# A change to a kernel

A Trainium2 kernel in Tile. Each change is traced through the code before it is run; then its result is given, and at the end why.

## The inputs

From the reference program:

~~~python
D_MODEL = 1024
BATCH = 1
SEQ = 1024
DEPTH = 1
HEAD_DIM = 64
ATTN_HEADS_PER_GROUP = 8
DILATED_GROUPS = ((128, 1), (512, 4), (2048, 16))
N_GROUPS = 3
ATTN_WIDTH = ATTN_HEADS_PER_GROUP * HEAD_DIM
N_ATTN_HEADS = N_GROUPS * ATTN_HEADS_PER_GROUP
QBLOCK = 128
N_BUCKETS = 32
MAX_DISTANCE = 2048
RWKV_HEADS = 8
RWKV_HEAD_SIZE = 64
RWKV_WIDTH = RWKV_HEADS * RWKV_HEAD_SIZE
DECAY_LORA = 64
AAA_LORA = 64
GN_EPS = 64e-5
RMS_EPS = 1e-6
QKV_COLS = 3 * N_GROUPS * ATTN_WIDTH
OFF_ATTN_GATE = QKV_COLS
OFF_RWKV = OFF_ATTN_GATE + ATTN_WIDTH
RWKV_SHIFT_COLS = 3 * RWKV_WIDTH + DECAY_LORA + AAA_LORA
OFF_RWKV_GATE = OFF_RWKV + RWKV_SHIFT_COLS
OFF_MERGE = OFF_RWKV_GATE + RWKV_WIDTH
IN_COLS = OFF_MERGE + 2 * D_MODEL
kernel_name = "hybrid_dilated_attn_rwkv7_gated_merge"
_drawn_inputs = setup_inputs
def setup_inputs(seed: int = 0) -> dict:
    key = jax.random.key(seed)
    ks = jax.random.split(key, 20)
    f32 = jnp.float32
    nrm = lambda k, shape: jax.random.normal(k, shape, f32)
    L = DEPTH
    return {
        "x": nrm(ks[0], (BATCH, SEQ, D_MODEL)),
        "pre_norm_gain": 1.0 + 0.05 * nrm(ks[1], (L, D_MODEL)),
        "w_in": nrm(ks[2], (L, D_MODEL, IN_COLS)) * D_MODEL ** -0.5,
        "rel_bias": 0.5 * nrm(ks[3], (N_BUCKETS, N_ATTN_HEADS)),
        "rwkv_shift_mix": jax.random.uniform(ks[4], (L, RWKV_SHIFT_COLS), f32),
        "rwkv_w0": jax.random.uniform(ks[5], (L, RWKV_WIDTH), f32, -6.0, 1.0),
        "rwkv_w_up": nrm(ks[6], (L, DECAY_LORA, RWKV_WIDTH)) * 0.5 * DECAY_LORA ** -0.5,
        "rwkv_a0": 0.5 * nrm(ks[7], (L, RWKV_WIDTH)),
        "rwkv_a_up": nrm(ks[8], (L, AAA_LORA, RWKV_WIDTH)) * 0.5 * AAA_LORA ** -0.5,
        "rwkv_k_k": 0.85 + 0.05 * nrm(ks[9], (L, RWKV_WIDTH)),
        "rwkv_k_a": 1.0 + 0.05 * nrm(ks[10], (L, RWKV_WIDTH)),
        "rwkv_r_k": 0.1 * nrm(ks[11], (L, RWKV_HEADS, RWKV_HEAD_SIZE)),
        "rwkv_ln_w": 1.0 + 0.05 * nrm(ks[12], (L, RWKV_WIDTH)),
        "rwkv_ln_b": 0.01 * nrm(ks[13], (L, RWKV_WIDTH)),
        "w_up_attn": nrm(ks[14], (L, ATTN_WIDTH, D_MODEL)) * ATTN_WIDTH ** -0.5,
        "w_up_rwkv": nrm(ks[15], (L, RWKV_WIDTH, D_MODEL)) * RWKV_WIDTH ** -0.5,
        "w_out": nrm(ks[16], (L, D_MODEL, D_MODEL)) * D_MODEL ** -0.5,
        "post_norm_gain": 1.0 + 0.05 * nrm(ks[17], (L, D_MODEL)),
    }
def setup_inputs(seed=0):
    import zlib
    import numpy as np
    out = dict(_drawn_inputs(seed))
    spreads = {}
    factors = {'rwkv_w_up': 3.391, 'rwkv_ln_b': 8.0}
    for name, (base, spread) in spreads.items():
        noise = np.random.default_rng([zlib.crc32(name.encode()), seed]).standard_normal(out[name].shape)
        drawn = base * np.exp(spread * noise) if base else spread * noise
        out[name] = __import__('jax').numpy.asarray(drawn.astype(out[name].dtype))
    for name, factor in factors.items():
        out[name] = (out[name] * factor).astype(out[name].dtype)
    return out
~~~

## The kernel

This version passes the check below. Parts that the changes do not touch are left out, as marked.

~~~python
import math
from contextlib import ExitStack
import concourse.bass as bass
import concourse.tile as tile
from concourse import mybir
from concourse.masks import make_identity
from concourse._compat import with_exitstack
F32 = mybir.dt.float32
F32R = mybir.dt.float32r
AF = mybir.ActivationFunctionType
ALU = mybir.AluOpType
PSUM = bass.MemoryType.PSUM
DRAM = bass.MemoryType.DRAM
P = 128
S = 1024
D = 1024
KT = 8
HD = 64
NH = 8
NPAIR = 4
AW = 512
RW = 512
OFF_Z = 4608
OFF_R = 5120
OFF_WA = OFF_R + 3 * RW
OFF_ZR = 6784
OFF_GA = 7296
OFF_GB = 8320
RMS_EPS = 1e-6
GN_EPS = 64e-5
C = 32
NC_ALL = S // C
SEG = 128
NSEG = S // SEG
HALF = 512
CPS = SEG // C
KAPPA = math.exp(-0.5)
NEG = -1.0e30
GROUPS = ((128, 1), (512, 4), (2048, 16))
# ... lines 40 to 53 left out
UNITS, L_COLS = attention_units()
GROUP_COLS = [sum(u[3] for u in UNITS if u[0] == g) for g in range(3)]
GROUP_BASE = [0, GROUP_COLS[0], GROUP_COLS[0] + GROUP_COLS[1]]
def constant_tables():
# ... lines 58 to 60 left out
    for g, (window, dil) in enumerate(GROUPS):
# ... lines 62 to 68 left out
        fill[0, g, 255 - rel] = 0.0
    i = np.arange(P)[:, None] % 64
    t = np.arange(64)[None, :]
    src, dst = i % 32, t % 32
    gmask = (np.where(t < 32, src < dst, src <= dst) * np.where(i < 32, -1.0, 1.0)).astype(np.float32)
    sel = np.zeros((2, 4, 4, 2, HD), np.float32)
    for h in range(2):
        for r in range(4):
            sel[h, r, r, h] = 1.0
    return dict(onehot=onehot.reshape(32, 1152), fill=fill.reshape(1, 1152), gmask=gmask, sel=sel.reshape(8, 512))
class Kernel:
    def __init__(self, ctx, tc, args):
        self.tc, self.nc, self.ctx, self.a = tc, tc.nc, ctx, args
        self.hi_on_dve = False
    def load_split(self, src, kt, col0):
        nc = self.nc
        out = []
        for k0 in range(0, kt, 4):
            st = self.wst.tile([P, 4, P], F32, name="wstage", tag="wstage")
            nc.sync.dma_start(st, src[k0 * P:(k0 + 4) * P, col0:col0 + P].rearrange("(k p) c -> p k c", p=P))
            hi = self.whl.tile([P, 4, P], F32R, name="whi", tag="whi")
            lo = self.whl.tile([P, 4, P], F32R, name="wlo", tag="wlo")
            self.split(st, hi, lo)
            out += [(hi[:, k], lo[:, k]) for k in range(4)]
        return out
    def split(self, x, hi, lo):
        if self.hi_on_dve:
            self.nc.vector.tensor_copy(hi, x)
        else:
            self.nc.scalar.copy(hi, x)
        self.nc.gpsimd.tensor_tensor(lo, x, hi.bitcast(F32), ALU.subtract)
    def proj(self, col0, evac):
        nc = self.nc
        w = self.load_split(self.w_in, KT, col0)
        for half in range(2):
            ps = self.acc.tile([P, 512], F32, name="acc", tag="acc")
            hh, hl = self.hT[half]
            for k, (hi, lo) in enumerate(w):
                nc.tensor.matmul(ps, hi, hh[:, k], start=k == 0, stop=False)
                nc.tensor.matmul(ps, hi, hl[:, k], start=False, stop=False)
                nc.tensor.matmul(ps, lo, hh[:, k], start=False, stop=k == KT - 1)
            evac(half, ps)
    def proj_span(self, col0, span, evac):
        nc = self.nc
        w = self.load_split(self.w_in, KT, col0)
        ps = self.acc.tile([P, 512], F32, name="acc", tag="acc")
        part = lambda half, lo, k: self.hT[half][lo][:, k].rearrange("p (r i) -> p r i", i=64)[
            :, :, 32 * span:32 * span + 32]
        for k, (hi, lo) in enumerate(w):
            for j, (wt, x) in enumerate(((hi, 0), (hi, 1), (lo, 0))):
                for half in range(2):
                    nc.tensor.matmul(ps[:, half * 256:half * 256 + 256], wt, part(half, x, k),
                                     start=k == 0 and j == 0 and half == 0, stop=k == KT - 1 and j == 2,
                                     skip_group_check=True)
        evac(ps)
    def nat(self, t, half):
        return t.rearrange("p (i r) -> p r i", r=16)[:, 8 * half:8 * half + 8]
    def gview(self, t, g, half):
        if g == 0:
            return self.nat(t, half)
        if g == 1:
            return t.rearrange("p (r i c) -> p c r i", r=4, c=4)[:, 2 * half:2 * half + 2]
        return t[:, 512 * half:512 * half + 512]
    def pview(self, ps, g):
        if g == 0:
            return ps.rearrange("p (r i) -> p r i", i=64)
        if g == 1:
            return ps.rearrange("p (c r i) -> p c r i", c=2, r=4)
        return ps
    def start(self):
        nc, tc, ctx, a = self.nc, self.tc, self.ctx, self.a
        pool = lambda **k: ctx.enter_context(tc.tile_pool(**k))
# ... lines 141 to 144 left out
        self.dram = pool(name="dram", bufs=1, space=DRAM)
        self.hstack = ExitStack()
        self.hpool = self.hstack.enter_context(tc.tile_pool(name="hT", bufs=1, side="right"))
        self.w_in = a["w_in"][0]
        self.ident = cst.tile([P, P], F32, name="ident")
        make_identity(nc, self.ident)
        self.eps = cst.tile([P, 3], F32, name="eps")
# ... lines 152 to 154 left out
        self.gain = cst.tile([P, KT], F32, name="gain")
# ... lines 156 to 158 left out
        with tc.tile_pool(name="xin", bufs=1) as xin, tc.tile_pool(name="xps", bufs=4, space=PSUM) as xps:
            for half in range(2):
                hh = self.hpool.tile([P, KT, 512], F32R, name=f"hh{half}")
                hl = self.hpool.tile([P, KT, 512], F32R, name=f"hl{half}")
                self.hT.append((hh, hl))
                xs = []
                for j in range(4):
                    t = half * 4 + j
                    x = xin.tile([P, D], F32, name="x", tag="x", bufs=5)
                    nc.sync.dma_start(x[0:64], xr[2 * t])
                    nc.sync.dma_start(x[64:128], xr[2 * t + 1])
                    sq = xin.tile([P, D], F32, name="sq", tag="sq", bufs=2)
                    st = xin.tile([P, 2], F32, name="st", tag="st", bufs=4)
# ... lines 172 to 174 left out
                    xn = xin.tile([P, D], F32, name="xn", tag="xn", bufs=5)
                    nc.vector.tensor_scalar(xn, x, st[:, 0:1], None, ALU.mult)
                    xs.append(xn)
                for k in range(KT):
                    ps = xps.tile([P, 512], F32, name="xT", tag="xT")
# ... lines 180 to 184 left out
    def bias_table(self):
        nc, tc, a = self.nc, self.tc, self.a
        self.bias_d = self.dram.tile([24, P, 384], F32, name="bias_d")
        with tc.tile_pool(name="bs", bufs=1) as bs, tc.tile_pool(name="bps", bufs=2, space=PSUM) as bps:
            oh = bs.tile([32, 1152], F32, name="oh")
            nc.sync.dma_start(oh, a["onehot"])
            rb = bs.tile([32, 24], F32, name="rb")
            nc.sync.dma_start(rb, a["rel_bias"])
            fl = bs.tile([24, 1152], F32, name="fl")
            nc.sync.dma_start(fl, bass.AP(tensor=a["fill"].tensor, offset=a["fill"].offset, ap=[[0, 24], [1, 1152]]))
            bsb = bs.tile([24, 1152], F32, name="bsb")
            for g in range(3):
                ps = bps.tile([P, 512], F32, name="pb", tag="pb")
# ... lines 198 to 203 left out
    def rwkv(self):
        nc, tc, a, cst = self.nc, self.tc, self.a, self.cst
        self.orw_d = self.dram.tile([NPAIR, P, S], F32, name="orw_d")
        self.szr_d = self.dram.tile([NPAIR, P, S], F32, name="szr_d")
        self.ga_d = self.dram.tile([KT, P, S], F32, name="ga_d")
        self.tb_d = self.dram.tile([KT, P, S], F32, name="tb_d")
        with ExitStack() as ctx:
            pool = lambda **k: ctx.enter_context(tc.tile_pool(**k))
# ... lines 212 to 216 left out
            vecs = rc.tile([P, 45], F32, name="vecs")
            used = [0]
            def cols(name, n):
                t = vecs[:, used[0]:used[0] + n]
                used[0] += n
                if name is None:
                    return t
                src = a[name]
                if len(src.shape) == 3:
                    src = src.rearrange("o h n -> o (h n)")
                nc.sync.dma_start(t, src.rearrange("o (k p) -> p (o k)", p=P))
                return t
# ... lines 229 to 236 left out
            self.sgn = rc.tile([P, 1], F32, name="sgn")
            nc.vector.memset(self.sgn, 1.0)
            nc.vector.memset(self.sgn[0:32], -1.0)
            nc.vector.memset(self.sgn[64:96], -1.0)
            self.k_a1 = cols(None, 4)
            for t in (self.w0, self.a0, self.k_a):
                nc.vector.tensor_scalar(t, t, 0.5, None, ALU.mult)
            nc.vector.tensor_scalar(self.k_a1, self.k_a, -1.0, 1.0, ALU.mult, ALU.add)
            self.waup = rc.tile([P, RW], F32, name="waup")
            nc.sync.dma_start(self.waup[0:64], a["rwkv_w_up"][0])
            nc.sync.dma_start(self.waup[64:128], a["rwkv_a_up"][0])
            self.gmask = rc.tile([P, 64], F32, name="gmask")
            nc.sync.dma_start(self.gmask, a["gmask"])
            self.blk = rc.tile([P, P], F32, name="blk")
            nc.vector.memset(self.blk, 0.0)
            nc.vector.memset(self.blk[0:64, 0:64], 1.0)
            nc.vector.memset(self.blk[64:128, 64:128], 1.0)
            self.blk_rk = rc.tile([P, NPAIR, P], F32, name="blk_rk")
            for p in range(NPAIR):
                nc.vector.tensor_scalar(self.blk_rk[:, p], self.blk, self.r_k[:, p:p + 1], None, ALU.mult)
            self.carry = rc.tile([P, 3, NPAIR, 1], F32, name="carry")
            self.smask = rc.tile([P, NPAIR * SEG], F32, name="smask")
# ... lines 259 to 261 left out
            for i in range(2):
                g = rc.tile([P, NPAIR, CPS, 3, C], F32, name=f"gt{i}")
                t = rc.tile([P, NPAIR, CPS, 2, C], F32, name=f"tt{i}")
                nc.vector.memset(g[:, :, :, 1], 0.0)
                nc.gpsimd.memset(t, 0.0)
                for r0 in (32, 96):
                    eye = self.ident[r0:r0 + C, None, None, r0:r0 + C].to_broadcast([C, NPAIR, CPS, C])
                    nc.vector.tensor_copy(g[r0:r0 + C, :, :, 1], eye)
                    nc.vector.tensor_copy(t[r0:r0 + C, :, :, 1], eye)
                v = rc.tile([P, NPAIR, CPS, 2 * C], F32, name=f"vt{i}")
                nc.gpsimd.memset(v[:, :, :, 0:C], 0.0)
                self.vt.append(v)
                self.gt.append(g)
                self.tt.append(t)
            self.st = rc.tile([P, NPAIR, HD], F32, name="state0")
            nc.vector.memset(self.st, 0.0)
            self.wa = rc.tile([P, S], F32, name="wa")
            raw = self.rw.tile([P, NPAIR, 1 + HALF], F32, name="raw0", tag="raw0")
            raw = raw.rearrange("p a t -> p (a t)")[:, 0:1 + S]
            nc.vector.memset(raw[:, 0:1], 0.0)
            self.proj(OFF_WA, lambda half, ps: nc.scalar.copy(self.nat(raw[:, 1:], half), self.pview(ps, 0)))
            for t0 in range(0, S, 512):
                d = self.t_("q").rearrange("p a t -> p (a t)")
                nc.gpsimd.tensor_tensor(d, raw[:, t0:t0 + 512], raw[:, t0 + 1:t0 + 513], ALU.subtract)
                nc.vector.scalar_tensor_tensor(self.wa[:, t0:t0 + 512], d, self.mix[:, 12:13],
                                               raw[:, t0 + 1:t0 + 513], ALU.mult, ALU.add)
            nc.scalar.activation(self.wa[0:64], self.wa[0:64], AF.Tanh)
            self.raws = {}
            for f in self.span_chunks(0):
                f()
            ready = [self.rwkv_prep(0), self.rwkv_prep(1)]
            fill = self.z_chunks() + [lambda d=d: self.gate(d, 1, self.rw) for d in range(KT)]
            done = 0
            for i in range(NSEG):
                with tc.high_priority():
                    steps = self.rwkv_chain(ready[i])
                if i + 2 < NSEG:
                    ready.append(self.rwkv_prep(i + 2))
                self.rwkv_post(ready[i])
                if i == 1:
                    now = self.span_chunks(1)
                else:
                    end = 5 if i == 0 else 5 + (len(fill) - 5) * (i - 1) // (NSEG - 2)
                    now, done = fill[done:end], end
                for j, f in enumerate(now):
                    if i == 0:
                        f()
                    else:
                        with tc.issue_after(steps[j * CPS // len(now)]):
                            f()
        self.gate_b_up()
    def gate(self, d, g, pool):
        nc = self.nc
        def evac(half, ps):
            t = pool.tile([P, 512], F32, name="tb", tag="zt")
            if g:
                nc.scalar.activation(t, ps, AF.Tanh, scale=0.5)
            else:
                nc.vector.tensor_copy(t, ps)
            nc.sync.dma_start((self.ga_d, self.tb_d)[g][d, :, half * 512:half * 512 + 512], t)
        self.proj((OFF_GA, OFF_GB)[g] + d * P, evac)
    def span_chunks(self, span):
        nc = self.nc
        self.raws[span] = []
        def chunk(p, i):
            if p == 0:
                raw = self.rw.tile([P, NPAIR, 1 + HALF], F32, name=f"raw{i}", tag=f"raw{i}")
                if span == 0:
                    nc.vector.memset(raw[:, :, 0:1], 0.0)
                else:
                    nc.vector.tensor_copy(raw[:, :, 0:1], self.carry[:, i])
                self.raws[span].append(raw)
            raw = self.raws[span][i]
            self.proj_span(OFF_R + i * RW + p * P, span,
                           lambda ps: nc.scalar.copy(raw[:, p, 1:].rearrange("p (i r) -> p r i", r=16),
                                                     ps.rearrange("p (r i) -> p r i", i=32)))
            if span == 0 and p == NPAIR - 1:
                nc.vector.tensor_copy(self.carry[:, i], raw[:, :, HALF:])
        return [lambda p=p, i=i: chunk(p, i) for i in range(3) for p in range(NPAIR)]
    def z_chunks(self):
        nc = self.nc
        def chunk(hp):
            def evac(half, ps):
                t = self.rw.tile([P, 512], F32, name="zt", tag="zt")
                nc.scalar.activation(t, ps, AF.Tanh, scale=0.5)
                nc.vector.scalar_tensor_tensor(t, t, 1.0, ps, ALU.add, ALU.mult)
                nc.sync.dma_start(self.szr_d[hp, :, half * 512:half * 512 + 512], t)
            self.proj(OFF_ZR + hp * P, evac)
        return [lambda hp=hp: chunk(hp) for hp in range(NPAIR)]
    def t_(self, tag, bufs=1):
        return self.rw.tile([P, NPAIR, SEG], F32, name=tag, tag=tag, bufs=bufs)
    def rwkv_prep(self, s):
        nc = self.nc
        span, t0 = divmod(s * SEG, HALF)
        col = lambda t, p: t[:, p:p + 1]
        pairs = range(NPAIR)
        r, k = self.t_("r"), self.t_("k")
        v = self.vt[s % 2]
        vv = v[:, :, :, C:]
        ch3 = lambda t: t.rearrange("p (c t) -> p c t", t=C)
        for raw, dst, m0 in zip(self.raws[span], (r, k, None), (0, 4, 8)):
            d = self.t_("cm")
            nc.gpsimd.tensor_tensor(d, raw[:, :, t0:t0 + SEG], raw[:, :, t0 + 1:t0 + 1 + SEG], ALU.subtract)
            for p in pairs:
                o = ch3(dst[:, p]) if dst is not None else vv[:, p]
                nc.vector.scalar_tensor_tensor(o, ch3(d[:, p]), self.mix[:, m0 + p:m0 + p + 1],
                                               ch3(raw[:, p, t0 + 1:t0 + 1 + SEG]), ALU.mult, ALU.add)
        sig, aa = self.t_("sig"), self.t_("aa")
        for lo, dst, b0 in ((0, sig, self.w0), (64, aa, self.a0)):
            ps = self.ps_g.tile([P, NPAIR, SEG], F32, name="pg", tag="pg")
            for p in pairs:
                nc.tensor.matmul(ps[:, p], self.waup[lo:lo + 64, p * P:(p + 1) * P],
                                 self.wa[lo:lo + 64, s * SEG:(s + 1) * SEG], start=True, stop=True)
            for p in pairs:
                nc.scalar.activation(dst[:, p], ps[:, p], AF.Tanh, bias=col(b0, p), scale=0.5)
        flat = lambda t: t.rearrange("p a t -> p (a t)")
        v4 = lambda t: t.rearrange("p a (c t) -> p a c t", t=C)
        c, cm = self.t_("c"), self.t_("cm")
        nc.vector.tensor_scalar(sig, sig, 1.0, None, ALU.add)
        nc.vector.tensor_tensor_scan(flat(c), self.smask, flat(sig), 0.0, ALU.mult, ALU.add)
        nc.gpsimd.tensor_tensor(cm, c, sig, ALU.subtract)
        q = self.t_("q")
        kk = self.t_("kk")
        for p in pairs:
            nc.scalar.activation(kk[:, p], k[:, p], AF.Copy, scale=col(self.k_k, p))
        nc.scalar.activation(q, kk, AF.Square)
        ps = self.ps_g.tile([P, NPAIR, SEG], F32, name="pg", tag="pg")
        nc.tensor.matmul(flat(ps), self.blk, flat(q), start=True, stop=True)
        rn = self.t_("rn")
        nc.scalar.activation(rn, ps, AF.Sqrt, bias=self.eps[:, 2:3])
        nc.vector.tensor_scalar(rn, rn, 1e-12, None, ALU.max)
        self.recip(flat(rn))
        nc.gpsimd.tensor_tensor(kk, kk, rn, ALU.mult)
        ew, ewm, ei = self.t_("q"), cm, self.t_("sig")
        wc = self.rw.tile([P, NPAIR, CPS, 1], F32, name="wc", tag="wc", bufs=2)
        nc.scalar.activation(ew, c, AF.Exp, scale=-0.5 * KAPPA)
        nc.scalar.activation(ewm, cm, AF.Exp, scale=-0.5 * KAPPA)
        nc.scalar.activation(ei, c, AF.Exp, scale=0.5 * KAPPA)
        nc.vector.tensor_copy(wc, v4(ew)[:, :, :, C - 1:C])
        ar = self.rw.tile([P, NPAIR, CPS, 2 * C], F32, name="ar", tag="ar", bufs=2)
        bk = self.rw.tile([P, NPAIR, CPS, 2 * C], F32, name="bk", tag="bk")
        nc.gpsimd.tensor_tensor(ar[:, :, :, 0:C], v4(kk), v4(ewm), ALU.mult)
        nc.gpsimd.tensor_tensor(ar[:, :, :, C:], v4(r), v4(ew), ALU.mult)
        nc.vector.scalar_tensor_tensor(kk, aa, 1.0, kk, ALU.add, ALU.mult)
        nc.vector.scalar_tensor_tensor(bk[:, :, :, 0:C], v4(kk), 0.5, v4(ei), ALU.mult, ALU.mult)
        for p in pairs:
            nc.scalar.activation(aa[:, p], aa[:, p], AF.Identity, bias=col(self.k_a1, p), scale=col(self.k_a, p))
        nc.gpsimd.tensor_tensor(k, k, aa, ALU.mult)
        nc.gpsimd.tensor_tensor(bk[:, :, :, C:], v4(k), v4(ei), ALU.mult)
        bw = []
        for p0, tag in ((0, "kk"), (2, "aa")):
            t = self.rw.tile([P, 2, CPS, 2 * C], F32, name="bw", tag=tag)
            nc.gpsimd.tensor_tensor(t, bk[:, p0:p0 + 2], wc[:, p0:p0 + 2].to_broadcast([P, 2, CPS, 2 * C]), ALU.mult)
            bw.append(t)
        gt, tt = self.gt[s % 2], self.tt[s % 2]
        bkt = self.rw.tile([P, NPAIR, CPS, HD], F32, name="bkt", tag="bkt", bufs=2)
        uv = self.rw.tile([P, NPAIR, CPS, HD], F32, name="uv", tag="uv", bufs=2)
        halves = (slice(0, 64), slice(64, 128))
        nh = NH * CPS
        tin_d = self.dram.tile([nh, C, C], F32, name=f"tin_d{s}")
        gm = self.gmask.rearrange("p (b t) -> p b t", t=C)[:, None].to_broadcast([P, 2 * CPS, 2, C])
        for p0 in (0, 2):
            ps = self.ps_g.tile([P, 2, CPS, 2 * C], F32, name="pg", tag="pg")
            for p in range(2):
                for ch in range(CPS):
                    for h in halves:
                        nc.tensor.matmul(ps[h, p, ch], bk[h, p0 + p, ch], ar[h, p0 + p, ch], start=True, stop=True)
            nc.vector.tensor_tensor(gt[:, p0:p0 + 2].rearrange("p a c b t -> p (a c) b t")[:, :, 0:3:2],
                                    ps.rearrange("p a c (b t) -> p (a c) b t", t=C), gm, ALU.mult)
        for h in range(2):
# ... lines 432 to 434 left out
        for src, dst in ((bw, bkt), ((v[:, 0:2], v[:, 2:4]), uv)):
            for p0 in (0, 2):
                ps = self.ps_g.tile([P, 2, CPS // 2, 2, HD], F32, name="pg", tag="pg")
                for p in range(2):
                    for j in range(CPS // 2):
                        nc.tensor.transpose(ps[:, p, j].rearrange("p h c -> p (h c)"),
                                            src[p0 // 2][:, p, 2 * j:2 * j + 2].rearrange("p c t -> p (c t)"), self.ident)
                for par, rows in enumerate(halves):
                    for h, out in enumerate(halves):
                        o = dst[out, p0:p0 + 2, par::2]
                        if src is bw:
                            nc.scalar.activation(o, ps[rows, :, :, h], AF.Copy, scale=self.sgn[rows])
                        else:
                            nc.scalar.copy(o, ps[rows, :, :, h])
        nc.gpsimd.tensor_tensor(r, r, k, ALU.mult)
        ps = self.ps_g.tile([P, NPAIR, SEG], F32, name="pg", tag="pg")
        for p in pairs:
            nc.tensor.matmul(ps[:, p], self.blk_rk[:, p], r[:, p], start=True, stop=True)
        bv = self.t_("bv", 2)
        nc.vector.tensor_tensor(v4(bv), v4(ps), vv, ALU.mult)
        x = self.rw.tile([nh, C, C], F32, name="xinv", tag="xinv", bufs=1)
        nc.sync.dma_start(x, tin_d)
        tm = self.rw.tile([nh, 240], F32, name="xtmp", tag="xtmp", bufs=1)
        for j in range(1, C - 1):
            n = C - 1 - j
            o = tm[:, :j * n].rearrange("p (m n) -> p m n", n=n)
            nc.vector.tensor_tensor(o, x[:, 0:j, j:j + 1].to_broadcast([nh, j, n]),
                                    x[:, j:j + 1, j + 1:].to_broadcast([nh, j, n]), ALU.mult)
            nc.vector.tensor_tensor(x[:, 0:j, j + 1:], x[:, 0:j, j + 1:], o, ALU.add)
        nc.vector.memset(x.rearrange("p s t -> p (s t)")[:, 0:C * C:C + 1], 1.0)
        x_d = self.dram.tile([nh, C, C], F32, name=f"x_d{s}")
        nc.sync.dma_start(x_d, x)
        for h in range(2):
            i0 = h * nh // 2
            nc.sync.dma_start(tt[h * 64:h * 64 + C, :, :, 0].rearrange("p a c t -> p (a c) t"),
                              x_d[i0:i0 + nh // 2].rearrange("c s t -> s c t"))
        return dict(ar=ar, gt=gt, bkt=bkt, uv=uv, tt=tt, wc=wc, bv=bv, s=s)
    def recip(self, t, step=128):
        for c0 in range(0, t.shape[-1], step):
            self.nc.vector.reciprocal(t[:, c0:c0 + step], t[:, c0:c0 + step])
    def rwkv_chain(self, sg):
        nc = self.nc
        ar, gt, bkt, uv, tt, wc = (sg[n] for n in ("ar", "gt", "bkt", "uv", "tt", "wc"))
        y = self.ps_y.tile([P, NPAIR, SEG], F32, name="y", tag="y")
        sg["y"] = y
        hs = ((slice(0, 64), slice(0, 32), slice(32, 64)), (slice(64, 128), slice(64, 96), slice(96, 128)))
        each = [(p, *h) for p in range(NPAIR) for h in hs]
        steps = []
        for ch in range(CPS):
            st = self.st
            sw = self.rw.tile([P, NPAIR, HD], F32, name="sw", tag="sw", bufs=1)
            nc.gpsimd.tensor_tensor(sw, st, wc[:, :, ch].to_broadcast([P, NPAIR, HD]), ALU.mult)
            ps = self.ps_ch.tile([P, NPAIR, HD], F32, name="rhs", tag="ch")
            rs = self.rw.tile([P, NPAIR, HD], F32, name="rhs_s", tag="rhs_s", bufs=1)
            for p, h, u, w in each:
                nc.tensor.matmul(ps[h, p], gt[w, p, ch, 0:2], uv[w, p, ch], start=p == 0, stop=False,
                                 skip_group_check=True)
            for p, h, u, w in each:
                nc.tensor.matmul(ps[u, p], ar[h, p, ch, 0:C], st[h, p], start=False, stop=True, skip_group_check=True)
            nc.vector.tensor_copy(rs, ps)
            ps = self.ps_ch.tile([P, NPAIR, HD], F32, name="upd", tag="ch")
            for p, h, u, w in each:
                nc.tensor.matmul(ps[h, p], tt[h, p, ch], rs[h, p], start=True, stop=True)
            nc.vector.tensor_copy(uv[:, :, ch], ps)
            ps = self.ps_ch.tile([P, NPAIR, HD], F32, name="snew", tag="ch")
            for p, h, u, w in each:
                nc.tensor.matmul(ps[h, p], bkt[h, p, ch], uv[h, p, ch], start=True, stop=True)
            sn = self.rw.tile([P, NPAIR, HD], F32, name="state", tag="state", bufs=2)
            nc.vector.tensor_tensor(sn, ps, sw, ALU.add)
            for p, h, u, w in each:
                o = y[h, p, ch * C:(ch + 1) * C]
                nc.tensor.matmul(o, uv[h, p, ch], gt[h, p, ch, 2], start=True, stop=False)
                last = nc.tensor.matmul(o, st[h, p], ar[h, p, ch, C:], start=False, stop=True)
            self.st = sn
            steps.append(last.ins)
        return steps
    def rwkv_post(self, sg):
        nc = self.nc
        flat = lambda t: t.rearrange("p a t -> p (a t)")
        ys = self.t_("q")
        nc.scalar.copy(ys, sg["y"])
        ps = self.ps_g.tile([P, NPAIR, SEG], F32, name="pg", tag="pg")
        nc.tensor.matmul(flat(ps), self.blk, flat(ys), start=True, stop=True)
        d = self.t_("c")
        nc.vector.scalar_tensor_tensor(d, ps, -1.0 / HD, ys, ALU.mult, ALU.add)
        nc.scalar.activation(ys, d, AF.Square)
        ps = self.ps_g.tile([P, NPAIR, SEG], F32, name="pg", tag="pg")
        nc.tensor.matmul(flat(ps), self.blk, flat(ys), start=True, stop=True)
        rs = self.t_("kk")
        nc.scalar.activation(rs, ps, AF.Sqrt, bias=self.eps[:, 1:2], scale=1.0 / HD)
        self.recip(flat(rs))
        nc.vector.tensor_tensor(d, d, rs, ALU.mult)
        for p in range(NPAIR):
            nc.vector.tensor_scalar(d[:, p], d[:, p], self.ln_w[:, p:p + 1], self.ln_b[:, p:p + 1], ALU.mult, ALU.add)
        nc.gpsimd.tensor_tensor(d, d, sg["bv"], ALU.add)
        t0 = sg["s"] * SEG
        nc.sync.dma_start(self.orw_d.rearrange("k p t -> p k t")[:, :, t0:t0 + SEG], d)
    def up_split(self, pool, k, src, name):
        hi = pool.tile([P, S], F32R, name=f"{name}h{k}", tag=f"{name}h{k}", bufs=1)
        lo = pool.tile([P, S], F32R, name=f"{name}l{k}", tag=f"{name}l{k}", bufs=1)
        self.split(src, hi, lo)
        return hi, lo
    def up(self, w, parts, d, evac):
        nc = self.nc
        w = self.load_split(w, NPAIR, d * P)
        for half in range(2):
            ps = self.acc.tile([P, 512], F32, name="acc", tag="acc")
            c = slice(half * 512, half * 512 + 512)
            for k, ((oh, ol), (hi, lo)) in enumerate(zip(parts, w)):
                nc.tensor.matmul(ps, hi, oh[:, c], start=k == 0, stop=False)
                nc.tensor.matmul(ps, hi, ol[:, c], start=False, stop=False)
                nc.tensor.matmul(ps, lo, oh[:, c], start=False, stop=k == NPAIR - 1)
            evac(half, ps)
    def gate_b_up(self):
        nc = self.nc
        self.mb_d = self.dram.tile([KT, P, S], F32, name="mb_d")
        with self.tc.tile_pool(name="gu", bufs=1) as gu:
            parts = []
            for k in range(NPAIR):
                o = gu.tile([P, S], F32, name="o", tag="o", bufs=2)
                z = gu.tile([P, S], F32, name="z", tag="z", bufs=2)
# ... lines 556 to 560 left out
            for d in range(KT):
                def evac(half, ps, d=d):
                    c = slice(half * 512, half * 512 + 512)
                    t = gu.tile([P, 512], F32, name="tbl", tag="tbl", bufs=3)
                    nc.sync.dma_start(t, self.tb_d[d, :, c])
                    nc.vector.scalar_tensor_tensor(t, t, 1.0, ps, ALU.add, ALU.mult)
                    nc.sync.dma_start(self.mb_d[d, :, c], t)
                self.up(self.a["w_up_rwkv"][0], parts, d, evac)
    def attention(self):
        nc, tc, a, cst = self.nc, self.tc, self.a, self.cst
        self.oat_d = self.dram.tile([NPAIR, P, S], F32, name="oat_d")
        self.n_md = 0
        self.hi_on_dve = True
        with ExitStack() as ctx:
            pool = lambda **k: ctx.enter_context(tc.tile_pool(**k))
# ... lines 576 to 580 left out
            for i in range(2):
                b = ac.tile([P, 640], F32, name=f"bias{i}")
                nc.vector.memset(b[:, 512:], NEG)
                self.bias.append(b)
            self.v = [ac.tile([P, 8, 2, P], F32R, name=f"v{g}") for g in range(3)]
            self.sel = ac.tile([8, 4, P], F32, name="sel")
# ... lines 587 to 591 left out
    def t4(self):
        return self.at.tile([P, S], F32, name="t4", tag="t4", bufs=5)
    def attn_pair(self, hp):
        nc = self.nc
        at = self.at
# ... lines 597 to 606 left out
        mx = at.tile([P, 3, 2, 8], F32, name="mx", tag="mx", bufs=2)
        L = [[at.tile([P, GROUP_COLS[g]], F32, name=f"L{h}{g}", tag=f"L{h}{g}") for g in range(3)] for h in range(2)]
        for g in range(3):
            qk = []
            for i, scale in ((0, 0.125), (1, 1.0)):
                hi = at.tile([P, S], F32R, name=f"qkh{i}", tag=f"qkh{i}")
                lo = at.tile([P, S], F32R, name=f"qkl{i}", tag=f"qkl{i}")
                def evac(half, ps, hi=hi, lo=lo, scale=scale):
                    pv = self.pview(ps, g)
                    nc.vector.tensor_scalar(self.gview(hi, g, half), pv, scale, None, ALU.mult)
                    nc.vector.scalar_tensor_tensor(self.gview(lo, g, half), pv, scale,
                                                   self.gview(hi, g, half).bitcast(F32), ALU.mult, ALU.subtract)
# ... lines 619 to 621 left out
            for h in range(2):
                rows = slice(h * 64, h * 64 + 64)
                for (ug, n, k0, w, lo_, bo) in UNITS:
                    if ug != g:
                        continue
                    ps = self.ps_w.tile([P, 512], F32, name="pw", tag="pw")
# ... lines 628 to 637 left out
            for b in range(2):
                ps = self.ps_w.tile([P, 512], F32, name="pw", tag="pw")
# ... lines 640 to 654 left out
        sm = at.tile([P, 3, 2, 8], F32, name="sm", tag="sm", bufs=2)
# ... lines 656 to 668 left out
        for h in range(2):
            pv = [self.ps_pv.tile([P, 512], F32, name="pv", tag="pv") for _ in range(2)]
            started = [False, False]
            for i0 in range(0, len(blocks), 4):
                grp = blocks[i0:i0 + 4]
                cw = len(grp) * P
                ps = self.ps_w.tile([P, 512], F32, name="pw", tag="pw")
                for j, (g, n, kb, l0) in enumerate(grp):
                    nc.tensor.transpose(ps[:, j * P:(j + 1) * P], L[h][g][:, l0:l0 + P], self.ident)
                ph = at.tile([P, 512], F32R, name="ph", tag="ph", bufs=2)
                pl = at.tile([P, 512], F32R, name="pl", tag="pl", bufs=2)
# ... lines 680 to 704 left out
        for half in range(2):
            c = slice(half * 512, half * 512 + 512)
            ps = self.ps_w.tile([P, 512], F32, name="pw", tag="pw")
# ... lines 708 to 711 left out
        for half in range(2):
            c = slice(half * 512, half * 512 + 512)
            t = at.tile([P, 512], F32, name="tz", tag="tz")
# ... lines 715 to 718 left out
    def compact(self, cols):
        nc, at = self.nc, self.at
        ps = self.ps_w.tile([P, 512], F32, name="pw", tag="pw")
        nc.tensor.transpose(ps[0:48, 0:P], cols.rearrange("p g h n -> p (g h n)"), self.ident)
        mt = at.tile([48, P], F32, name="mt", tag="mt", bufs=2)
# ... lines 724 to 726 left out
        md = self.dram.tile([48, P], F32, name=f"md{self.n_md}")
        self.n_md += 1
        nc.sync.dma_start(md, mt)
        t = [at.tile([8, 256], F32, name=f"cg{i}", tag=f"cg{i}") for i in range(3)]
# ... lines 731 to 737 left out
    def expand(self, n01, m):
        nc, at = self.nc, self.at
        mt = at.tile([48, P], F32, name="mt2", tag="mt", bufs=2)
        mg = at.tile([48, P], F32, name="mtg", tag="mt", bufs=2)
        md = self.dram.tile([48, P], F32, name=f"md{self.n_md}")
# ... lines 743 to 752 left out
        ps = self.ps_w.tile([P, 512], F32, name="pw", tag="pw")
        nc.tensor.transpose(ps[:, 0:48], mt, self.ident[0:48, 0:48])
        nm = at.tile([P, 3, 2, 8], F32, name="nm", tag="nm", bufs=2)
        nc.vector.tensor_scalar(nm.rearrange("p g h n -> p (g h n)"), ps[:, 0:48], -1.0, None, ALU.mult)
        return nm
    def pv_views(self, pv, g, n, half, pt):
        if g == 0:
            out = pv.rearrange("p (r i) -> p r i", i=64)[:, :, 8 * n:8 * n + 8]
            return out, pt.rearrange("p (i r) -> p r i", r=16)[:, 8 * half:8 * half + 8]
        if g == 1:
            r4, blk = n // 2, n % 2
            out = pv.rearrange("p (c r i) -> p c r i", c=2, r=4)[:, :, r4, 32 * blk:32 * blk + 32]
            return out, pt.rearrange("p (i c) -> p c i", c=4)[:, 2 * half:2 * half + 2]
        return pv[:, (n % 4) * P:(n % 4 + 1) * P], pt
    def finish(self):
        nc, tc, a = self.nc, self.tc, self.a
        with ExitStack() as ctx:
            pool = lambda **k: ctx.enter_context(tc.tile_pool(**k))
# ... lines 771 to 773 left out
            pg = fin.tile([P, D], F32, name="pgain")
# ... lines 775 to 777 left out
            for half in range(2):
                hi = wo.tile([P, KT, 512], F32R, name=f"woh{half}")
                lo = wo.tile([P, KT, 512], F32R, name=f"wol{half}")
                wout.append((hi, lo))
            mh = [fin.tile([P, S], F32R, name=f"mh{d}") for d in range(KT)]
            ml = [fin.tile([P, S], F32R, name=f"ml{d}") for d in range(KT)]
            with tc.tile_pool(name="fu", bufs=1) as fu:
                parts = []
                for k in range(NPAIR):
                    o = fu.tile([P, S], F32, name="o", tag="o", bufs=2)
                    nc.sync.dma_start(o, self.oat_d[k])
                    parts.append(self.up_split(fu, k, o, "oat"))
                for d in range(KT):
                    def evac(half, ps, d=d):
                        c = slice(half * 512, half * 512 + 512)
                        t = fu.tile([P, 512], F32, name="tal", tag="tal", bufs=2)
                        m = fu.tile([P, 512], F32, name="mbl", tag="mbl", bufs=2)
                        nc.sync.dma_start(t, self.ga_d[d, :, c])
                        nc.sync.dma_start(m, self.mb_d[d, :, c])
                        nc.scalar.activation(t, t, AF.Tanh, scale=0.5)
                        nc.vector.scalar_tensor_tensor(t, t, 1.0, ps, ALU.add, ALU.mult)
                        nc.vector.tensor_tensor(t, t, m, ALU.add)
                        nc.scalar.activation(mh[d][:, c], t, AF.Copy, scale=0.5)
                        nc.vector.scalar_tensor_tensor(ml[d][:, c], t, 0.5, mh[d][:, c].bitcast(F32),
                                                       ALU.mult, ALU.subtract)
                    self.up(a["w_up_attn"][0], parts, d, evac)
            fo = pool(name="fo", bufs=2)
            for cb in range(8):
                hi, lo = wout[cb // 4]
                cs = slice((cb % 4) * P, (cb % 4 + 1) * P)
                for k0 in (0, 4):
                    st = self.wst.tile([P, 4, P], F32, name="wstage", tag="wstage")
# ... lines 810 to 814 left out
            for t in range(8):
                x = fo.tile([P, D], F32, name="x", tag="x", bufs=2)
                nc.sync.dma_start(x[0:64], xr[2 * t])
                nc.sync.dma_start(x[64:128], xr[2 * t + 1])
                o = fo.tile([P, D], F32, name="o", tag="o", bufs=2)
                sq = fo.tile([P, 512], F32, name="sq", tag="sq", bufs=1)
                st = fo.tile([P, 4], F32, name="st", tag="st", bufs=2)
                ts = slice(t * P, (t + 1) * P)
                for half in range(2):
                    ps = self.acc.tile([P, 512], F32, name="acc", tag="acc")
# ... lines 825 to 840 left out
def hybrid_layer(ctx, tc, args):
    k = Kernel(ctx, tc, args)
    k.start()
    k.bias_table()
    k.rwkv()
    k.attention()
    k.finish()
_INS = ["x", "pre_norm_gain", "w_in", "rel_bias", "rwkv_shift_mix", "rwkv_w0", "rwkv_w_up", "rwkv_a0", "rwkv_a_up",
        "rwkv_k_k", "rwkv_k_a", "rwkv_r_k", "rwkv_ln_w", "rwkv_ln_b", "w_up_attn", "w_up_rwkv", "w_out",
        "post_norm_gain"]
def kernel(**inputs):
# ... lines 852 to 860 left out
    for name, a in given.items():
        arrays[f"in_{name}_dram"] = a
        args[name] = nc.dram_tensor(f"in_{name}_dram", a.shape, _mybir.dt.from_np(a.dtype), kind="ExternalInput").ap()
    args["out"] = nc.dram_tensor("out_0_dram", (1, S, D), _mybir.dt.float32, kind="ExternalOutput").ap()
# ... lines 865 to 869 left out
~~~

## The check

Each version is built for the chip and then run in the instruction-level simulator with its race detector on. The run must end, and the outputs must be finite and agree with the reference within bounds. A version can fail by a data race, a semaphore race, a deadlock, NaN or inf, wrong values, a read of memory that it has not written, or a refusal by the build. The simulator fills memory that was never written with NaN and refuses most reads of bytes that still belong to an earlier tile. Tile gives a tile its slot at its first write; tiles of one tag take their slots in the order in which the code first writes them, while other ready work may be reordered; a deadlock over slots is found when the kernel is built. The race detector takes semaphore waits and drains, with what follows from them, as order. Queue order serves between TensorE's matmuls and transposes, except in the row-tile case below; on another engine it does not order a compute instruction's write after an earlier compute instruction's read, whatever the distance. It also counts as data races, when nothing orders them, two engines on one PSUM bank and 32-partition quadrant, reads included; two matmuls from different row tiles of one tiling mode into one bank and quadrant; and two Pool instructions in which different Q7 cores both read or both write the same 16 partitions, the cores being counted from each operand's start partition. A wait on an engine's compute instruction covers its earlier compute instructions. Most reads of SBUF or PSUM bytes last written under another tensor's name are refused, padding included.

## Change 1, to the kernel above

~~~diff
--- before.py
+++ after.py
@@ -251,10 +251,18 @@
             nc.vector.memset(self.blk, 0.0)
             nc.vector.memset(self.blk[0:64, 0:64], 1.0)
             nc.vector.memset(self.blk[64:128, 64:128], 1.0)
-            self.blk_rk = rc.tile([P, NPAIR, P], F32, name="blk_rk")
+            self.hs = rc.tile([P, NPAIR, 2 * NPAIR], F32, name="hs")
+            nc.vector.memset(self.hs, 0.0)
             for p in range(NPAIR):
-                nc.vector.tensor_scalar(self.blk_rk[:, p], self.blk, self.r_k[:, p:p + 1], None, ALU.mult)
-            self.carry = rc.tile([P, 3, NPAIR, 1], F32, name="carry")
+                for h in range(2):
+                    nc.vector.memset(self.hs[h * 64:h * 64 + 64, p, 2 * p + h:2 * p + h + 1], 1.0)
+            self.selp = rc.tile([2 * NPAIR, NPAIR, P], F32, name="selp")
+            ps = self.ps_g.tile([P, NPAIR, SEG], F32, name="pg", tag="pg")
+            for p in range(NPAIR):
+                nc.tensor.transpose(ps[0:2 * NPAIR, p], self.hs[:, p], self.ident)
+            nc.vector.tensor_copy(self.selp, ps[0:2 * NPAIR])
+            self.mhalf = rc.tile([P, 1], F32, name="mhalf")
+            nc.vector.memset(self.mhalf, -0.5)
             self.smask = rc.tile([P, NPAIR * SEG], F32, name="smask")
             nc.vector.memset(self.smask, 1.0)
             nc.vector.memset(self.smask.rearrange("p (c t) -> p c t", t=C)[:, :, 0:1], 0.0)
@@ -276,8 +284,7 @@
             self.st = rc.tile([P, NPAIR, HD], F32, name="state0")
             nc.vector.memset(self.st, 0.0)
             self.wa = rc.tile([P, S], F32, name="wa")
-            raw = self.rw.tile([P, NPAIR, 1 + HALF], F32, name="raw0", tag="raw0")
-            raw = raw.rearrange("p a t -> p (a t)")[:, 0:1 + S]
+            raw = self.rw.tile([P, 1 + S], F32, name="waraw", tag="xinv")
             nc.vector.memset(raw[:, 0:1], 0.0)
             self.proj(OFF_WA, lambda half, ps: nc.scalar.copy(self.nat(raw[:, 1:], half), self.pview(ps, 0)))
             for t0 in range(0, S, 512):
@@ -286,7 +293,10 @@
                 nc.vector.scalar_tensor_tensor(self.wa[:, t0:t0 + 512], d, self.mix[:, 12:13],
                                                raw[:, t0 + 1:t0 + 513], ALU.mult, ALU.add)
             nc.scalar.activation(self.wa[0:64], self.wa[0:64], AF.Tanh)
-            self.raws = {}
+            self.raw_d = self.dram.tile([3, NPAIR, P, 1 + S], F32, name="raw_d")
+            zero = rc.tile([P, 3 * NPAIR], F32, name="zero")
+            nc.vector.memset(zero, 0.0)
+            nc.sync.dma_start(self.raw_d.rearrange("i p q t -> q (i p) t")[:, :, 0:1], zero[:, :, None])
             for f in self.span_chunks(0):
                 f()
             ready = [self.rwkv_prep(0), self.rwkv_prep(1)]
@@ -313,7 +323,7 @@
     def gate(self, d, g, pool):
         nc = self.nc
         def evac(half, ps):
-            t = pool.tile([P, 512], F32, name="tb", tag="zt")
+            t = pool.tile([P, 512], F32, name="tb", tag="zt", bufs=2)
             if g:
                 nc.scalar.activation(t, ps, AF.Tanh, scale=0.5)
             else:
@@ -322,27 +332,37 @@
         self.proj((OFF_GA, OFF_GB)[g] + d * P, evac)
     def span_chunks(self, span):
         nc = self.nc
-        self.raws[span] = []
         def chunk(p, i):
-            if p == 0:
-                raw = self.rw.tile([P, NPAIR, 1 + HALF], F32, name=f"raw{i}", tag=f"raw{i}")
-                if span == 0:
-                    nc.vector.memset(raw[:, :, 0:1], 0.0)
-                else:
-                    nc.vector.tensor_copy(raw[:, :, 0:1], self.carry[:, i])
-                self.raws[span].append(raw)
-            raw = self.raws[span][i]
-            self.proj_span(OFF_R + i * RW + p * P, span,
-                           lambda ps: nc.scalar.copy(raw[:, p, 1:].rearrange("p (i r) -> p r i", r=16),
-                                                     ps.rearrange("p (r i) -> p r i", i=32)))
-            if span == 0 and p == NPAIR - 1:
-                nc.vector.tensor_copy(self.carry[:, i], raw[:, :, HALF:])
+            def evac(ps):
+                t = self.rw.tile([P, HALF], F32, name="rv", tag="zt", bufs=2)
+                nc.scalar.copy(t.rearrange("p (i r) -> p r i", r=16), ps.rearrange("p (r i) -> p r i", i=32))
+                nc.sync.dma_start(self.raw_d[i, p, :, 1 + span * HALF:1 + (span + 1) * HALF], t)
+            self.proj_span(OFF_R + i * RW + p * P, span, evac)
         return [lambda p=p, i=i: chunk(p, i) for i in range(3) for p in range(NPAIR)]
+    def by_head(self, q, scale, add, floor):
+        nc = self.nc
+        n = 2 * NPAIR
+        ps = self.ps_g.tile([P, NPAIR, SEG], F32, name="pg", tag="pg")
+        for p in range(NPAIR):
+            nc.tensor.matmul(ps[:, 0, 2 * p:2 * p + 2], q[:, p], self.hs[:, p, 2 * p:2 * p + 2], start=True, stop=True)
+        rn = self.rw.tile([P, n], F32, name="rn", tag="rn", bufs=2)
+        if floor:
+            nc.vector.tensor_scalar(rn, ps[:, 0, 0:n], floor, None, ALU.max)
+        else:
+            nc.vector.tensor_scalar(rn, ps[:, 0, 0:n], scale, add, ALU.mult, ALU.add)
+        nc.gpsimd.tensor_tensor(rn, rn, self.mhalf.to_broadcast([P, n]), ALU.pow)
+        nc.tensor.transpose(ps[0:n, 1], rn, self.ident)
+        rt = self.rw.tile([n, SEG], F32, name="rt", tag="rt")
+        nc.vector.tensor_copy(rt, ps[0:n, 1])
+        out = self.ps_g.tile([P, NPAIR, SEG], F32, name="pg", tag="pg")
+        for p in range(NPAIR):
+            nc.tensor.matmul(out[:, p], self.selp[:, p], rt, start=True, stop=True)
+        return out
     def z_chunks(self):
         nc = self.nc
         def chunk(hp):
             def evac(half, ps):
-                t = self.rw.tile([P, 512], F32, name="zt", tag="zt")
+                t = self.rw.tile([P, 512], F32, name="zt", tag="zt", bufs=2)
                 nc.scalar.activation(t, ps, AF.Tanh, scale=0.5)
                 nc.vector.scalar_tensor_tensor(t, t, 1.0, ps, ALU.add, ALU.mult)
                 nc.sync.dma_start(self.szr_d[hp, :, half * 512:half * 512 + 512], t)
@@ -352,20 +372,21 @@
         return self.rw.tile([P, NPAIR, SEG], F32, name=tag, tag=tag, bufs=bufs)
     def rwkv_prep(self, s):
         nc = self.nc
-        span, t0 = divmod(s * SEG, HALF)
         col = lambda t, p: t[:, p:p + 1]
         pairs = range(NPAIR)
-        r, k = self.t_("r"), self.t_("k")
+        r, k = self.t_("r", 2), self.t_("k", 2)
         v = self.vt[s % 2]
         vv = v[:, :, :, C:]
         ch3 = lambda t: t.rearrange("p (c t) -> p c t", t=C)
-        for raw, dst, m0 in zip(self.raws[span], (r, k, None), (0, 4, 8)):
+        for i, (dst, m0) in enumerate(((r, 0), (k, 4), (None, 8))):
+            raw = self.rw.tile([P, NPAIR, 1 + SEG], F32, name=f"raw{i}", tag=f"raw{i}")
+            nc.sync.dma_start(raw, self.raw_d[i].rearrange("p q t -> q p t")[:, :, s * SEG:s * SEG + SEG + 1])
             d = self.t_("cm")
-            nc.gpsimd.tensor_tensor(d, raw[:, :, t0:t0 + SEG], raw[:, :, t0 + 1:t0 + 1 + SEG], ALU.subtract)
+            nc.gpsimd.tensor_tensor(d, raw[:, :, 0:SEG], raw[:, :, 1:], ALU.subtract)
             for p in pairs:
                 o = ch3(dst[:, p]) if dst is not None else vv[:, p]
-                nc.vector.scalar_tensor_tensor(o, ch3(d[:, p]), self.mix[:, m0 + p:m0 + p + 1],
-                                               ch3(raw[:, p, t0 + 1:t0 + 1 + SEG]), ALU.mult, ALU.add)
+                nc.vector.scalar_tensor_tensor(o, ch3(d[:, p]), self.mix[:, m0 + p:m0 + p + 1], ch3(raw[:, p, 1:]),
+                                               ALU.mult, ALU.add)
         sig, aa = self.t_("sig"), self.t_("aa")
         for lo, dst, b0 in ((0, sig, self.w0), (64, aa, self.a0)):
             ps = self.ps_g.tile([P, NPAIR, SEG], F32, name="pg", tag="pg")
@@ -385,20 +406,14 @@
         for p in pairs:
             nc.scalar.activation(kk[:, p], k[:, p], AF.Copy, scale=col(self.k_k, p))
         nc.scalar.activation(q, kk, AF.Square)
-        ps = self.ps_g.tile([P, NPAIR, SEG], F32, name="pg", tag="pg")
-        nc.tensor.matmul(flat(ps), self.blk, flat(q), start=True, stop=True)
-        rn = self.t_("rn")
-        nc.scalar.activation(rn, ps, AF.Sqrt, bias=self.eps[:, 2:3])
-        nc.vector.tensor_scalar(rn, rn, 1e-12, None, ALU.max)
-        self.recip(flat(rn))
-        nc.gpsimd.tensor_tensor(kk, kk, rn, ALU.mult)
+        nc.vector.tensor_tensor(kk, kk, self.by_head(q, 1.0, 0.0, 1e-24), ALU.mult)
         ew, ewm, ei = self.t_("q"), cm, self.t_("sig")
         wc = self.rw.tile([P, NPAIR, CPS, 1], F32, name="wc", tag="wc", bufs=2)
         nc.scalar.activation(ew, c, AF.Exp, scale=-0.5 * KAPPA)
         nc.scalar.activation(ewm, cm, AF.Exp, scale=-0.5 * KAPPA)
         nc.scalar.activation(ei, c, AF.Exp, scale=0.5 * KAPPA)
         nc.vector.tensor_copy(wc, v4(ew)[:, :, :, C - 1:C])
-        ar = self.rw.tile([P, NPAIR, CPS, 2 * C], F32, name="ar", tag="ar", bufs=2)
+        ar = self.rw.tile([P, NPAIR, CPS, 2 * C], F32, name="ar", tag="ar", bufs=3)
         bk = self.rw.tile([P, NPAIR, CPS, 2 * C], F32, name="bk", tag="bk")
         nc.gpsimd.tensor_tensor(ar[:, :, :, 0:C], v4(kk), v4(ewm), ALU.mult)
         nc.gpsimd.tensor_tensor(ar[:, :, :, C:], v4(r), v4(ew), ALU.mult)
@@ -409,8 +424,8 @@
         nc.gpsimd.tensor_tensor(k, k, aa, ALU.mult)
         nc.gpsimd.tensor_tensor(bk[:, :, :, C:], v4(k), v4(ei), ALU.mult)
         bw = []
-        for p0, tag in ((0, "kk"), (2, "aa")):
-            t = self.rw.tile([P, 2, CPS, 2 * C], F32, name="bw", tag=tag)
+        for p0 in (0, 2):
+            t = self.rw.tile([P, 2, CPS, 2 * C], F32, name="bw", tag=f"bw{p0}")
             nc.gpsimd.tensor_tensor(t, bk[:, p0:p0 + 2], wc[:, p0:p0 + 2].to_broadcast([P, 2, CPS, 2 * C]), ALU.mult)
             bw.append(t)
         gt, tt = self.gt[s % 2], self.tt[s % 2]
@@ -446,10 +461,11 @@
                             nc.scalar.activation(o, ps[rows, :, :, h], AF.Copy, scale=self.sgn[rows])
                         else:
                             nc.scalar.copy(o, ps[rows, :, :, h])
+        for p in pairs:
+            nc.scalar.activation(r[:, p], r[:, p], AF.Copy, scale=col(self.r_k, p))
         nc.gpsimd.tensor_tensor(r, r, k, ALU.mult)
         ps = self.ps_g.tile([P, NPAIR, SEG], F32, name="pg", tag="pg")
-        for p in pairs:
-            nc.tensor.matmul(ps[:, p], self.blk_rk[:, p], r[:, p], start=True, stop=True)
+        nc.tensor.matmul(flat(ps), self.blk, flat(r), start=True, stop=True)
         bv = self.t_("bv", 2)
         nc.vector.tensor_tensor(v4(bv), v4(ps), vv, ALU.mult)
         x = self.rw.tile([nh, C, C], F32, name="xinv", tag="xinv", bufs=1)
@@ -469,9 +485,6 @@
             nc.sync.dma_start(tt[h * 64:h * 64 + C, :, :, 0].rearrange("p a c t -> p (a c) t"),
                               x_d[i0:i0 + nh // 2].rearrange("c s t -> s c t"))
         return dict(ar=ar, gt=gt, bkt=bkt, uv=uv, tt=tt, wc=wc, bv=bv, s=s)
-    def recip(self, t, step=128):
-        for c0 in range(0, t.shape[-1], step):
-            self.nc.vector.reciprocal(t[:, c0:c0 + step], t[:, c0:c0 + step])
     def rwkv_chain(self, sg):
         nc = self.nc
         ar, gt, bkt, uv, tt, wc = (sg[n] for n in ("ar", "gt", "bkt", "uv", "tt", "wc"))
@@ -511,19 +524,14 @@
     def rwkv_post(self, sg):
         nc = self.nc
         flat = lambda t: t.rearrange("p a t -> p (a t)")
-        ys = self.t_("q")
+        ys = self.t_("ys")
         nc.scalar.copy(ys, sg["y"])
         ps = self.ps_g.tile([P, NPAIR, SEG], F32, name="pg", tag="pg")
         nc.tensor.matmul(flat(ps), self.blk, flat(ys), start=True, stop=True)
-        d = self.t_("c")
+        d = self.t_("d")
         nc.vector.scalar_tensor_tensor(d, ps, -1.0 / HD, ys, ALU.mult, ALU.add)
         nc.scalar.activation(ys, d, AF.Square)
-        ps = self.ps_g.tile([P, NPAIR, SEG], F32, name="pg", tag="pg")
-        nc.tensor.matmul(flat(ps), self.blk, flat(ys), start=True, stop=True)
-        rs = self.t_("kk")
-        nc.scalar.activation(rs, ps, AF.Sqrt, bias=self.eps[:, 1:2], scale=1.0 / HD)
-        self.recip(flat(rs))
-        nc.vector.tensor_tensor(d, d, rs, ALU.mult)
+        nc.vector.tensor_tensor(d, d, self.by_head(ys, 1.0 / HD, GN_EPS, None), ALU.mult)
         for p in range(NPAIR):
             nc.vector.tensor_scalar(d[:, p], d[:, p], self.ln_w[:, p:p + 1], self.ln_b[:, p:p + 1], ALU.mult, ALU.add)
         nc.gpsimd.tensor_tensor(d, d, sg["bv"], ALU.add)
~~~

### Trace

1. Hunks in order.
- `blk_rk` and `carry` go; `hs` [128,4,8], `selp` [8,4,128] (four transposes through a "pg" tile) and `mhalf` come.
- The wa staging tile becomes `waraw` [128,1025], tag "xinv".
- `raw_d` [3,4,128,1025] in DRAM replaces `self.raws`; column 0 is zeroed by DMA.
- `gate`: tag "zt" gets bufs=2.
- `span_chunks` evacuates through `rv` (tag "zt") into `raw_d`. The new `by_head` uses two "pg" tiles, `rn`, `rt` and a Pool `pow`.
- `z_chunks`: "zt" gets bufs=2.
- `rwkv_prep`: `r` and `k` get two buffers; `raw{i}` [128,4,129] is loaded per segment.
- `kk` is normalised with `by_head`; `ar` gets bufs=3.
- `bw` gets tags "bw0" and "bw2".
- `r_k` is applied to `r` on ScalarE, then one `blk` matmul follows.
- `recip` is removed.
- `rwkv_post`: tags "ys" and "d", and `by_head` for the variance.

2. Selectors. `hs[c,p,2p+h]` is 1 for c in 64h..64h+63, after a full zero memset. The memsets start at partitions 0 and 64. `transpose(ps[0:8, p], hs[:, p], ident)` maps [128,8] to [8,128]. All four p are written before `tensor_copy(self.selp, ps[0:8])`, so that copy reads only written bytes and `selp[j,p,c] = hs[c,p,j]`.

3. `by_head` arithmetic. The stationary operand `q[:, p]` is [128 channels, 128 tokens] and the moving one is [128,2], so the output is tokens × 2 heads.
- p=0 fills columns 0:2, p=1 fills 2:4, p=3 fills 6:8.
- Does `start=True` for p=1 destroy columns 0:2? The Trainium skill, "PSUM — Partial Sum Buffer", says that a first matmul clears the written-bits and leaves the data. Nothing accumulates here, so `ps[:, 0, 0:8]` holds all eight sums.
- The transpose gives `rt[j,t]`, and `out[c,p,t] = Σ_j selp[j,p,c]·rt[j,t]` selects row 2p + c//64.
- With floor 1e-24, `max(s,1e-24)^-0.5` equals `1/max(sqrt(s),1e-12)`, at most 1e12. The zeros in `selp` therefore multiply finite values. The old bias `eps[:, 2:3]` is set in lines left out.
- With floor `None` the else branch gives `(s/64 + 64e-5)^-0.5`, the group-norm factor.

4. Engines and banks in `by_head`.
- `ps` is 4·128·4 = 2048 B, one bank. TensorE writes it, VectorE reads it into `rn`, Pool updates `rn`, TensorE writes `ps[0:8, 1]`, VectorE copies. The transpose reads `rn`, so its wait follows the VectorE read of the bank by data.
- The Pool instruction has only SBUF operands, all starting at partition 0, so each Q7 core keeps to its own 16 partitions. The same holds for its Pool neighbours in prep and post.
- The four K=8 matmuls read `selp` and `rt` from partition 0. They share one row tile, and queue order serves.
- `tensor_tensor(kk, kk, out)` runs on VectorE with a single PSUM input, which is legal; the old Pool placement would not have been.
- On whether Pool accepts `ALU.pow` the Trainium skill does not say; this stays an open risk.

5. `raw_d` writers against readers. Span 0 writes columns 1..512, span 1 writes 513..1024, and the zero DMA writes column 0 for all 12 (i,p).
- s=0 reads 0..128, s=3 reads 384..512, s=4 reads 512..640, s=7 reads 896..1024, the last valid index.
- Code order: prep(0) and prep(1) follow span 0; trip i=0 traces prep(2); trip i=1 traces prep(3) and then `span_chunks(1)`; trip i=2 traces prep(4). Each read is traced after its writers on the same DRAM tile, so Tile makes the load wait on the stores.
- Column 512 holds token 511, which is what `carry` supplied.
- The view `(i r)` with r=16 is unchanged, so the token order is the same.
- The zero DMA moves 128·12 = 1536 single elements, 96 per engine. The limit in the Trainium skill, "DMA: Bandwidth & Descriptors", is 65,535 per engine. That page calls such patterns costly in descriptors and gives no refusal.

6. `waraw` on "xinv". The memset covers column 0 and `proj` covers 1..1024; the reads reach `t0 + 513` exclusive, column 1024. Its readers finish without needing prep, so `x` obtains the slot. `x` is filled whole by `dma_start(x, tin_d)` under its own name before the loop reads it.

7. The bonus term. `ar[..., C:]` reads `r` on Pool before ScalarE rescales `r` in place; Tile tracks that write-after-read on the tile. The old sum was Σ blk·r_k·(r·k); the new one is Σ blk·(r_k·r·k), the same value. N is 512, one bank.

8. Slots: can a cycle form?
- `bv` has two slots, and prep(2) is traced before post(0). `bv(2)` waits for post(0), holding its "pg" tile meanwhile. Post(0) needs three "pg" tiles where it needed two.
- Are two of them live together? The mean tile is released once `d` is written, before `Square` feeds `by_head`. `ps` is released by the `rt` copy, which `out`'s first matmul needs anyway. One free slot at a time suffices. The bufs of `ps_g` are in lines left out; the old post(0) faced the same held tile, so at least two slots exist.
- Post no longer shares "q", "c" or "kk" with prep, which removes waits.
- "zt" tiles are each released by a store that depends on nothing later. Span 1 queues behind the steps of chain(1), and chain(1) needs only prep(1).
- `raw{i}` is released by the mix inside its own prep. No cycle appears.

9. SBUF in the rwkv phase, padded to 32 B.
- Removed: 3·8224 + 2048 (`rn`) + 2048 (`blk_rk`) + 64 = 28,832.
- Added: 3·2080 + 2048 ("zt") + 4096 (`r`, `k`) + 4096 (`ar`) + 4096 (`bw`) + 4096 (`ys`, `d`) + 64 + 512 + 32 + 128 + 2048 + 32 + 64 = 27,552.
- The phase shrinks by 1,280 B.
- The call of `gate` with g=0 is in lines left out; its pool may grow by 2,048 B, and that total cannot be formed.

10. Removed waits. `carry` ordered span 1 after span 0, and the single raw slots held span 1 behind prep(3). Span 1 now writes columns 513 and up while prep(3) reads up to 512, which is disjoint. `recip` had no other printed caller.

11. Weighing. No printed line gives a certain fault. The possible ones are all refusals at build: `pow` on Pool, the element-wise zero DMA, and 2 KiB more in the pool of the other `gate` call. The riskiest new access is prep(4)'s load of columns 512..640, closed by `now = self.span_chunks(1)` being traced in trip i=1, ahead of it. The version is expected to pass.

Verdict before the run: it passes the check (chance of passing: 64 in 100).

### Result

The version passed the check.

## Why change 1 passed

A near version failed with a data race:

~~~text
PsumBankConflict: PSUM bank conflict (core 0): PE WRITE(pg_1313) and the earlier PE WRITE(pg_1313) both use PSUM bank 6, partitions 0-31, and nothing orders them: the earlier instruction is PE instruction #726 and engine PE is only synchronized with PE instructions through #721. PSUM collision: two Tensor Engine matmuls from different row tiles (stationary operands at SBUF partitions 0 and 32, tiling mode 32x128) write the same PSUM bank quadrant (partitions 0-127 and 0-127) without ordering. The PE array runs different row tiles of one tiling mode concurrently; on trn2 this is NRT error 1004 (PSUM_COLLISION) at 4 or more fp32 columns per matmul and silently wrong sums at 1-2 columns.
[cut]
~~~

From that version to this one (the hunks that bear on the fault; one other is left out):

~~~diff
--- before.py
+++ after.py
@@ -253,17 +252,16 @@
             nc.vector.memset(self.blk[0:64, 0:64], 1.0)
             nc.vector.memset(self.blk[64:128, 64:128], 1.0)
-            self.hs4 = rc.tile([P, NPAIR, 32], F32, name="hs4")
-            nc.vector.memset(self.hs4, 0.0)
-            nc.vector.memset(self.hs4[0:64, :, 0], 1.0)
-            nc.vector.memset(self.hs4[64:128, :, 1], 1.0)
-            self.selp = rc.tile([P, P], F32, name="selp")
+            self.hs = rc.tile([P, NPAIR, 2 * NPAIR], F32, name="hs")
+            nc.vector.memset(self.hs, 0.0)
+            for p in range(NPAIR):
+                for h in range(2):
+                    nc.vector.memset(self.hs[h * 64:h * 64 + 64, p, 2 * p + h:2 * p + h + 1], 1.0)
+            self.selp = rc.tile([2 * NPAIR, NPAIR, P], F32, name="selp")
             ps = self.ps_g.tile([P, NPAIR, SEG], F32, name="pg", tag="pg")
-            nc.tensor.transpose(ps[:, 0], self.hs4.rearrange("p a c -> p (a c)"), self.ident)
-            nc.vector.tensor_copy(self.selp, ps[:, 0])
+            for p in range(NPAIR):
+                nc.tensor.transpose(ps[0:2 * NPAIR, p], self.hs[:, p], self.ident)
+            nc.vector.tensor_copy(self.selp, ps[0:2 * NPAIR])
             self.mhalf = rc.tile([P, 1], F32, name="mhalf")
             nc.vector.memset(self.mhalf, -0.5)
-            self.rn = [rc.tile([P, NPAIR, 32], F32, name=f"rn{i}") for i in range(2)]
-            for t in self.rn:
-                nc.vector.memset(t, 0.0)
             self.smask = rc.tile([P, NPAIR * SEG], F32, name="smask")
             nc.vector.memset(self.smask, 1.0)
@@ -344,23 +342,20 @@
     def by_head(self, q, scale, add, floor):
         nc = self.nc
-        self.n_rn += 1
-        rn = self.rn[self.n_rn % 2]
+        n = 2 * NPAIR
         ps = self.ps_g.tile([P, NPAIR, SEG], F32, name="pg", tag="pg")
         for p in range(NPAIR):
-            nc.tensor.matmul(ps[:, 0, 2 * p:2 * p + 2], q[:, p], self.hs4[:, 0, 0:2], start=True, stop=True)
-        n8 = rn[:, :, 0:2]
-        sums = ps[:, 0, 0:2 * NPAIR].rearrange("p (a h) -> p a h", h=2)
+            nc.tensor.matmul(ps[:, 0, 2 * p:2 * p + 2], q[:, p], self.hs[:, p, 2 * p:2 * p + 2], start=True, stop=True)
+        rn = self.rw.tile([P, n], F32, name="rn", tag="rn", bufs=2)
         if floor:
-            nc.vector.tensor_scalar(n8, sums, floor, None, ALU.max)
+            nc.vector.tensor_scalar(rn, ps[:, 0, 0:n], floor, None, ALU.max)
         else:
-            nc.vector.tensor_scalar(n8, sums, scale, add, ALU.mult, ALU.add)
-        nc.gpsimd.tensor_tensor(n8, n8, self.mhalf[:, :, None].to_broadcast([P, NPAIR, 2]), ALU.pow)
-        nc.tensor.transpose(ps[:, 1], rn.rearrange("p a c -> p (a c)"), self.ident)
-        rt = self.rw.tile([P, SEG], F32, name="rt", tag="rt")
-        nc.vector.tensor_copy(rt, ps[:, 1])
+            nc.vector.tensor_scalar(rn, ps[:, 0, 0:n], scale, add, ALU.mult, ALU.add)
+        nc.gpsimd.tensor_tensor(rn, rn, self.mhalf.to_broadcast([P, n]), ALU.pow)
+        nc.tensor.transpose(ps[0:n, 1], rn, self.ident)
+        rt = self.rw.tile([n, SEG], F32, name="rt", tag="rt")
+        nc.vector.tensor_copy(rt, ps[0:n, 1])
         out = self.ps_g.tile([P, NPAIR, SEG], F32, name="pg", tag="pg")
         for p in range(NPAIR):
-            rows = slice(32 * p, 32 * p + 32)
-            nc.tensor.matmul(out[:, p], self.selp[rows], rt[rows], start=True, stop=True)
+            nc.tensor.matmul(out[:, p], self.selp[:, p], rt, start=True, stop=True)
         return out
     def z_chunks(self):
~~~

The broadcast-back matmuls in `by_head` were the easiest place to break. All four write `out`, a "pg" tile of 4·128·4 = 2048 B per partition, one bank, on partitions 0-127.

The rule is printed with the check, which excepts different row tiles from TensorE queue order. The Trainium skill, "PSUM — Partial Sum Buffer", states it too: different row tiles may not access one bank at once, and software must order them.

The near version ran `nc.tensor.matmul(out[:, p], self.selp[rows], rt[rows], ...)` with `rows = slice(32 * p, 32 * p + 32)`, so the stationary operands started at partitions 0, 32, 64 and 96. The message names partitions 0 and 32, tiling mode 32x128, outputs on 0-127, bank 6; this fits p=0 and p=1, likely the pair #726 opens. It agrees with that page on error 1004.

The passing line is `nc.tensor.matmul(out[:, p], self.selp[:, p], rt, start=True, stop=True)`. `selp` is [8,4,128] and `rt` is [8,128], both from partition 0. The pair is chosen along the free dimension, so all four matmuls share one row tile and queue order serves. `selp[j,p,c] = hs[c,p,j]` picks row 2p + c//64. The chip was not run.

The trace in hindsight. Step 4 decided it: "They share one row tile, and queue order serves", the very risk the near version hit. One clause of step 8 is too narrow: "chain(1) needs only prep(1)" leaves out the state `self.st` that chain(1) reads from chain(0). Chain(0) stands earlier in the code and waits for nothing of span 1, so the finding of no cycle is unaffected. The sums 28,832 and 27,552 recount.

Steps 3, 8 and 9 rested on left-out lines: `eps[:, 2:3]`, the bufs of `ps_g` (the "at least two slots" was inferred) and the pool of the g=0 `gate` call.

The result settles, for build and simulator only, `ALU.pow` on Pool, the element-wise zero DMA, the extra "zt" buffer and the absence of a slot cycle.

To carry over. When a change adds several small-K matmuls that write one PSUM tile, check the start partition of each stationary operand: different row tiles of one tiling mode into one bank and quadrant are not ordered by the TensorE queue, while operands selected along the free dimension from one start partition are.
